# A change to a kernel

A Trainium2 kernel in Tile for eight cores. Each change is traced through the code before it is run; then its result is given, and at the end why.

## The inputs

From the reference program:

~~~python
D_MODEL = 1024
BATCH = 1
SEQ = 512
DEPTH = 1
CONV_WIDTH = 1024
CONV_K = 3
MLSTM_HEADS = 8
MLSTM_DQK = 128
MLSTM_DV = 128
MLSTM_CHUNK = 64
MLSTM_QK_W = MLSTM_HEADS * MLSTM_DQK
MLSTM_V_W = MLSTM_HEADS * MLSTM_DV
RMS_EPS = 1e-6
N_BRANCHES = 2
N_EXPERTS = 64
N_GROUPS = 8
TOPK_GROUPS = 4
GROUP_SCORE_TOPK = 2
TOP_K = 8
D_EXPERT = 256
D_SHARED = 256
ROUTED_SCALE = 2.5
PLE_DIM = 256
ALPHA = (2 * DEPTH) ** 0.25
BETA = (8 * DEPTH) ** -0.25
LN_EPS = 1e-5
IN_WIDTH = 3 * CONV_WIDTH + 2 * MLSTM_QK_W + 2 * MLSTM_V_W + 2 * MLSTM_HEADS + N_BRANCHES * D_MODEL
kernel_name = 'hybrid_conv_mlstm_moe_deepnorm'
_drawn_inputs = setup_float32
def setup_float32(seed: int = 0) -> dict:
    key = jax.random.key(0)
    ks = jax.random.split(key, 32)
    def nrm(k, shape, scale):
        return jax.random.normal(k, shape, jnp.float32) * scale
    H = MLSTM_HEADS
    return {
        'x': nrm(ks[0], (BATCH, SEQ, D_MODEL), 1.0),
        'p': nrm(ks[1], (DEPTH, BATCH, SEQ, PLE_DIM), 1.0),
        'w_in': nrm(ks[2], (DEPTH, D_MODEL, IN_WIDTH), D_MODEL ** -0.5),
        'conv_w': nrm(ks[3], (DEPTH, CONV_K, CONV_WIDTH), CONV_K ** -0.5),
        'b_igate': nrm(ks[4], (DEPTH, H), 0.1),
        'b_fgate': jnp.linspace(3.0, 6.0, H, dtype=jnp.float32)[None, :] + nrm(ks[5], (DEPTH, H), 0.1),
        'mlstm_norm_g': 1.0 + nrm(ks[6], (DEPTH, MLSTM_V_W), 0.02),
        'w_branch_a': nrm(ks[7], (DEPTH, CONV_WIDTH, D_MODEL), BETA * CONV_WIDTH ** -0.5),
        'w_branch_b': nrm(ks[8], (DEPTH, MLSTM_V_W, D_MODEL), BETA * MLSTM_V_W ** -0.5),
        'w_out': nrm(ks[9], (DEPTH, D_MODEL, D_MODEL), BETA * D_MODEL ** -0.5),
        'ln1_g': 1.0 + nrm(ks[10], (DEPTH, D_MODEL), 0.02),
        'ln1_b': nrm(ks[11], (DEPTH, D_MODEL), 0.02),
        'w_router': nrm(ks[12], (DEPTH, D_MODEL, N_EXPERTS), D_MODEL ** -0.5),
        'router_bias': nrm(ks[13], (DEPTH, N_EXPERTS), 0.01),
        'w_exp_gate': nrm(ks[14], (DEPTH, N_EXPERTS, D_MODEL, D_EXPERT), D_MODEL ** -0.5),
        'w_exp_up': nrm(ks[15], (DEPTH, N_EXPERTS, D_MODEL, D_EXPERT), D_MODEL ** -0.5),
        'w_exp_down': nrm(ks[16], (DEPTH, N_EXPERTS, D_EXPERT, D_MODEL), BETA * D_EXPERT ** -0.5),
        'w_sh_gate': nrm(ks[17], (DEPTH, D_MODEL, D_SHARED), D_MODEL ** -0.5),
        'w_sh_up': nrm(ks[18], (DEPTH, D_MODEL, D_SHARED), D_MODEL ** -0.5),
        'w_sh_down': nrm(ks[19], (DEPTH, D_SHARED, D_MODEL), BETA * D_SHARED ** -0.5),
        'w_ple_gate': nrm(ks[20], (DEPTH, D_MODEL, D_MODEL), D_MODEL ** -0.5),
        'w_ple_proj': nrm(ks[21], (DEPTH, PLE_DIM, D_MODEL), BETA * PLE_DIM ** -0.5),
        'ln2_g': 1.0 + nrm(ks[22], (DEPTH, D_MODEL), 0.02),
        'ln2_b': nrm(ks[23], (DEPTH, D_MODEL), 0.02),
    }
def setup_float32(seed=0):
    import zlib
    import numpy as np
    out = dict(_drawn_inputs(seed))
    spreads = {}
    factors = {'b_igate': 64.0, 'mlstm_norm_g': 4.488, 'ln2_g': 7.997, 'ln2_b': 8.225}
    for name, (base, spread) in spreads.items():
        noise = np.random.default_rng([zlib.crc32(name.encode()), seed]).standard_normal(out[name].shape)
        drawn = base * np.exp(spread * noise) if base else spread * noise
        out[name] = __import__('jax').numpy.asarray(drawn.astype(out[name].dtype))
    for name, factor in factors.items():
        out[name] = (out[name] * factor).astype(out[name].dtype)
    return out
def setup_inputs():
    return {k: jnp.asarray(v).astype(jnp.bfloat16) for k, v in setup_float32(0).items()}
~~~

## The kernel

This version passes the check below. Parts that the changes do not touch are left out, as marked.

~~~python
from concourse import mybir
import concourse.bass as bass
from concourse.libnrt import CoreAddress, get_dma_mask_from_physical, logical_to_physical_core_id
ACT = mybir.ActivationFunctionType
ALU = mybir.AluOpType
BF = mybir.dt.bfloat16
F32 = mybir.dt.float32
ALPHA = 2.0 ** 0.25
N_CORES = 8
CAP = 32
LIMIT = CAP
WINDOW = 4000
WOUT_TOP, BEFORE_MX, BEFORE_X1, AFTER_X1 = 6, 2, 7, 2
def input_shard_spec():
    sh = ("core_a", "core_b", "hbm")
    return {
        "conv_w": (None, None, sh),
        "b_igate": (None, sh),
        "b_fgate": (None, sh),
        "mlstm_norm_g": (None, sh),
        "w_branch_a": (None, None, sh),
        "w_branch_b": (None, None, sh),
        "w_exp_gate": (None, sh, None, None),
        "w_exp_up": (None, sh, None, None),
        "w_exp_down": (None, sh, None, None),
        "w_sh_gate": (None, None, sh),
        "w_sh_up": (None, None, sh),
        "w_sh_down": (None, sh, None),
        "w_ple_gate": (None, None, sh),
        "w_ple_proj": (None, None, sh),
    }
def kernel(tc, ins, outs):
    nc = tc.nc
    out = outs[0]
    G = [list(range(N_CORES))]
    pid = nc.sync.partition_id()
    vpid = nc.vector.partition_id()
    def sync_dep(later, earlier, why):
        tc.add_manual_dep(
            later.ins,
            earlier.ins.name,
            mybir.DependencyInfo(mybir.DependencyClass.Sync, mybir.DependencyReason.DATA),
            reason=why,
        )
    with tc.sbuf_pool(name="sb", bufs=1) as sb, tc.psum_pool(name="ps", bufs=8) as psp, tc.manual_schedule():
        def ps(shape, dt=F32, name="ps"):
            return psp.tile(shape, dt, name=name, tag="ps")
        pools = {"cur": sb}
        def P(shape, dt, name, tag=None):
            return sb.tile(shape, dt, name=name, tag=tag or name)
        mixctx = tc.sbuf_pool(name="mix", bufs=1)
        pools["cur"] = mixctx.__enter__()
        def T(shape, dt, name, tag=None, bufs=None):
            kw = {"bufs": bufs} if bufs else {}
            return pools["cur"].tile(shape, dt, name=name, tag=tag or name, **kw)
# ... lines 56 to 63 left out
        col = {CI: 0, CO: 1024, CV: 2048, Q: 3072, K: 4096, V: 5120, O: 6144, M0: 7184, M1: 8208}
        def load_win(b):
            nc.sync.dma_start(
                out=wvg[:, :, 0:128] if b == V else win[:, b],
                in_=ins["w_in"][0, :, bass.ds(pid * 128 + col[b], 128)].rearrange("(k p) c -> p k c", p=128),
            )
# ... lines 70 to 90 left out
        lnp = {}
        def load_ln(nm):
            lnp[nm] = P([128, 512], BF, nm)
            for f in range(2):
                load(lnp[nm][64 * f:64 * f + 64, :], ins[nm][0, 512 * f:512 * f + 512].partition_broadcast(64))
        chain = []
        behind, pending = [], []
        window = [WINDOW]
        def load(out, in_, ns=120):
            d = nc.sync.dma_start(out=out, in_=in_)
            if pending:
                sync_dep(d, pending.pop(), "leave the queue to the exchange")
            total = ns
            for before, ns_before in reversed(chain):
                if total + ns_before > window[0]:
                    sync_dep(d, before, "keep few loads in flight")
                    break
                total += ns_before
            chain.append((d, ns))
        psb = T([128, 4, 256], BF, "psb")
        load(psb[:], ins["p"][0, 0].rearrange("(p t) c -> p t c", t=4), 760)
        wpp = P([128, 2, 128], BF, "wpp")
        load(wpp[:], ins["w_ple_proj"][0].rearrange("(k p) c -> p k c", p=128))
        load_ln("ln1_g")
        load_ln("ln1_b")
        wrb = P([128, 8, 64], BF, "wrb")
        load(wrb[:].rearrange("p (f c) e -> p f c e", f=2), ins["w_router"][0].rearrange("(f p c) e -> p f c e", f=2, c=4), 370)
        rbb = P([64, 64], BF, "rbb")
        load(rbb[:], ins["router_bias"][0].partition_broadcast(64))
        xres = P([128, 512], BF, "xres")
        for f in range(2):
            load(xres[64 * f:64 * f + 64, :], x[0, bass.ds(pid * 64, 64), 512 * f:512 * f + 512])
        wout = P([128, 8, 1024], BF, "wout", tag="big16")
        def load_wout(qs):
            for q in qs:
                load(wout[:, q], ins["w_out"][0, 128 * q:128 * q + 128], 790)
        load_wout(range(WOUT_TOP))
        wpg = P([128, 8, 128], BF, "wpg")
        wsgu = P([128, 2, 8, 32], BF, "wsgu")
        wg = P([128, 8, 8, 256], BF, "wg")
        wu = P([128, 8, 8, 256], BF, "wu")
        wd = P([128, 8, 2, 1024], BF, "wd")
        wsd = P([128, 1024], BF, "wsd")
        todo = []
        for e in range(8):
            for dst, src in ((wg, "w_exp_gate"), (wu, "w_exp_up"), (wd, "w_exp_down")):
                for h in range(2):
                    if dst is wd:
                        todo.append((wd[:, e, h], ins[src][0, e, 128 * h:128 * h + 128]))
                    else:
                        todo.append((dst[:, e, 4 * h:4 * h + 4], ins[src][0, e].rearrange("(p k) c -> p k c", k=8)[:, 4 * h:4 * h + 4]))
        def load_experts(n):
            for _ in range(min(n, len(todo))):
                d, src = todo.pop(0)
                load(d, src, 790)
        marks = P([1, 8], F32, "marks")
        def mark():
            behind.append(nc.gpsimd.memset(marks[:, len(behind) % 8:len(behind) % 8 + 1], 0.0))
            pending.append(behind[-1])
        ident = P([128, 128], BF, "ident")
        identf = P([128, 128], F32, "identf")
        alphaI = P([128, 2, 128], BF, "alphaI")
        trii = P([128, 128], F32, "trii")
        tris = P([128, 128], BF, "tris")
        onesf = P([128, 128], F32, "onesf")
        pair = P([128, 128], F32, "pair")
        iota = P([128, CAP], F32, "iota")
        iota8 = P([1, 8], F32, "iota8")
        nc.gpsimd.iota(iota8[:], pattern=[[1, 8]], base=0, channel_multiplier=0, allow_small_or_imprecise_dtypes=True)
        half_m = P([128, 1], F32, "half_m")
        warm_in = P([128, 512], BF, "warm_in")
# ... lines 162 to 167 left out
        nc.vector.memset(warm_in[:], 0.0)
        nc.gpsimd.memset(half_m[:], -0.5)
        nc.gpsimd.memset(onesf[:], 1.0)
        nc.scalar.preload_act_table_set("natural_log_exp_and_others")
# ... lines 172 to 181 left out
        nc.vector.scalar_tensor_tensor(out=alphaI[:, 1, :], in0=identf[:], scalar=ALPHA, in1=alphaI[:, 0, :], op0=ALU.mult, op1=ALU.subtract)
        def warm(n, cols=512):
            p = ps([128, 512], name="warm")
            for _ in range(n):
                nc.tensor.matmul(out=p[:, 0:cols], lhsT=ident[:], rhs=warm_in[:, 0:cols], start=True, stop=True)
        warm(5)
        def bcast(dst, src, stream=0, **kw):
            with tc.collective(replica_groups=G, shared_outs=[dst], sems=1, stream=stream) as cc:
                inc = cc.remote_dma_broadcast_einops(dst, src, remote_sem=cc.sems[0], **kw)
                cc.wait_inc(cc.sems[0], inc, acquire=[dst])
# ... lines 192 to 231 left out
        po = ps([128, 4, 128])
        def zo(i):
            for k in range(8):
                nc.tensor.matmul(out=po[:, i, :], lhsT=xT[:, k, 128 * i:128 * i + 128], rhs=win[:, O, k, :], start=(k == 0), stop=(k == 7))
# ... lines 236 to 252 left out
        nc.scalar.copy(ogt[:], po[:])
        def zT(b):
            p = ps([128, 512])
            for k in range(8):
                nc.tensor.matmul(out=p[:], lhsT=win[:, b, k, :], rhs=xT[:, k, :], start=(k == 0), stop=(k == 7))
            return p
# ... lines 259 to 262 left out
        D = []
        for i in range(4):
            Di = T([128, 512 - 128 * i], BF, f"D{i}")
            nc.scalar.activation(Di[:], pM[:, 128 * i:512], ACT.Exp, scale=-1.0, bias=av[:, i:i + 1])
            nc.gpsimd.affine_select(out=Di[:, 0:128], in_=Di[:, 0:128], pattern=[[1, 128]], compare_op=ALU.is_ge, fill=0.0, base=0, channel_multiplier=-1)
            D.append(Di)
        cwf = T([128, 3], F32, "cwf")
        nc.gpsimd.tensor_copy(cwf[:], cw[:])
        nc.vector.tensor_tensor(out=u[:, 2:514], in0=zT(CV)[:], in1=cit[:], op=ALU.mult)
        cvt = T([128, 512], F32, "cvt")
        nc.vector.tensor_scalar(out=cvt[:], in0=u[:, 0:512], scalar1=cwf[:, 0:1], scalar2=None, op0=ALU.mult)
        nc.vector.scalar_tensor_tensor(out=cvt[:], in0=u[:, 1:513], scalar=cwf[:, 1:2], in1=cvt[:], op0=ALU.mult, op1=ALU.add)
        nc.vector.scalar_tensor_tensor(out=cvt[:], in0=u[:, 2:514], scalar=cwf[:, 2:3], in1=cvt[:], op0=ALU.mult, op1=ALU.add)
        kT = T([128, 512], BF, "kT")
        nc.vector.tensor_copy(kT[:], zT(K)[:])
        qT = T([128, 512], BF, "qT")
        nc.scalar.mul(qT[:], zT(Q)[:], 128.0 ** -0.5)
        nc.scalar.activation(ogt[:], ogt[:], ACT.Tanh, scale=0.5)
        rbf = P([64, 64], F32, "rbf")
        nc.gpsimd.tensor_copy(rbf[:], rbb[:])
        ng2 = T([128, 128], F32, "ng2")
        nc.gpsimd.tensor_scalar(out=ng2[:], in0=ngb[:], scalar1=0.5, scalar2=None, op0=ALU.mult)
        pco = ps([128, 512])
        def part(p, b, ks):
            for k in ks:
                nc.tensor.matmul(out=p[:], lhsT=win[:, b, k, :], rhs=xT[:, k, :], start=(k == 0), stop=(k == 7))
        part(pco, CO, range(0, 4))
        W = []
        for i in range(4):
# ... lines 292 to 294 left out
            nc.vector.tensor_tensor(out=Wi[:], in0=pS[:], in1=D[i][:], op=ALU.mult)
            W.append(Wi)
        pMt = ps([128, 4])
        for i in range(4):
            nc.tensor.matmul(out=pMt[:, i:i + 1], lhsT=Mr[:, 128 * i:128 * i + 128], rhs=onesf[0:1, 0:1], start=True, stop=True)
        enm = T([128, 4], F32, "enm")
        nc.vector.tensor_tensor(out=enm[:], in0=pMt[:], in1=Fc[:], op=ALU.add)
        nc.scalar.activation(enm[:], enm[:], ACT.Exp, scale=-1.0)
        part(pco, CO, range(4, 8))
        nc.gpsimd.tensor_scalar(out=ogt[:], in0=ogt[:], scalar1=1.0, scalar2=None, op0=ALU.add)
        nc.gpsimd.tensor_tensor(out=ogt[:], in0=ogt[:], in1=ng2[:].unsqueeze(1).to_broadcast([128, 4, 128]), op=ALU.mult)
        pnd = [ps([128, 2, 129]), ps([128, 2, 129])]
        for j in range(4):
            for i in range(j + 1):
                nc.tensor.matmul(out=pnd[j // 2][:, j % 2, :], lhsT=W[i][:, 128 * (j - i):128 * (j - i) + 128], rhs=va[:, i, :], start=(i == 0), stop=(i == j))
        yaT = T([128, 512], BF, "yaT")
        nc.vector.tensor_tensor(out=yaT[:], in0=pco[:], in1=cvt[:], op=ALU.mult)
        ybT = T([128, 512], BF, "ybT", tag="cit")
        gt0 = T([128, 512], BF, "gt0")
        gt1 = T([128, 512], BF, "gt1")
        inc = ccb.remote_dma_broadcast_einops(yaA[:], yaT[:], remote_sem=ccb.sems[0], repeat="R (p k) f -> S (R p) k f", sizes={"k": 8})
        ccb.wait_inc(ccb.sems[0], inc, acquire=[yaA[:]])
        mark()
        load_wout(range(WOUT_TOP, WOUT_TOP + 1))
        pm1 = ps([128, 512])
        part(pm1, M1, range(8))
        ssq = T([128, 4], F32, "ssq")
        junk = T([128, 128], F32, "junk")
        den = T([128, 4], F32, "den")
        t2 = T([128, 4], F32, "t2")
        for h in range(2):
            nc.scalar.activation(den[:, 2 * h:2 * h + 2], pnd[h][:, :, 128], ACT.Abs)
        for j in range(4):
            nc.scalar.activation(junk[:], pnd[j // 2][:, j % 2, 0:128], ACT.Square, scale=128.0 ** -0.5, accum_out=ssq[:, j:j + 1])
        nc.vector.tensor_tensor(out=den[:], in0=den[:], in1=enm[:], op=ALU.max)
        nc.vector.scalar_tensor_tensor(out=t2[:], in0=den[:], scalar=1e-6, in1=den[:], op0=ALU.mult, op1=ALU.mult)
        nc.vector.tensor_tensor(out=t2[:], in0=t2[:], in1=ssq[:], op=ALU.add)
        sc = T([128, 4], F32, "sc")
        nc.gpsimd.tensor_tensor(out=sc[:], in0=t2[:], in1=half_m[:].to_broadcast([128, 4]), op=ALU.pow)
        nc.scalar.activation(gt1[:], pm1[:], ACT.Tanh, scale=0.5)
        pm0 = ps([128, 512])
# ... lines 336 to 350 left out
        inc = ccb.remote_dma_broadcast_einops(ybA, ybT[:], remote_sem=ccb.sems[1], repeat="R (p k) f -> S (R p) k f", sizes={"k": 8})
        ccb.wait_inc(ccb.sems[1], inc, acquire=[ybA])
        cxb.__exit__(None, None, None)
        mxA = T([128, 8, 64], BF, "mxA")
        x1A = P([128, 8, 1024], BF, "x1big", tag="big16b")[:, 0:4, :]
        gA = P([128, 4, 8], BF, "gA")
        cx = tc.collective(replica_groups=G, shared_outs=[mxA[:], x1A, gA[:]], sems=3, stream=1)
        cc = cx.__enter__()
        mark()
        load_wout(range(WOUT_TOP + 1, 8))
        load(wpg[:], ins["w_ple_gate"][0].rearrange("(p k) c -> p k c", k=8), 760)
        load(wsgu[:, 0], ins["w_sh_gate"][0].rearrange("(p k) c -> p k c", k=8), 180)
        load(wsgu[:, 1], ins["w_sh_up"][0].rearrange("(p k) c -> p k c", k=8), 180)
        load_experts(BEFORE_MX)
        for g in (gt0, gt1):
            nc.gpsimd.tensor_scalar(out=g[:], in0=g[:], scalar1=0.5, scalar2=0.5, op0=ALU.mult, op1=ALU.add)
        mxa = T([128, 512], F32, "mxa", tag="f0")
        nc.vector.tensor_tensor(out=mxa[:], in0=gt0[:], in1=pA[:], op=ALU.mult)
        pgb = ps([128, 2, 4, 128], BF)
        for n, nm in enumerate(("ln1_g", "ln1_b")):
            for c in range(4):
                nc.tensor.transpose(out=pgb[:, n, c, :], in_=lnp[nm][:].rearrange("q (p c) -> q c p", c=4)[:, c, :], identity=ident[:])
        gbT = T([128, 2, 4, 2, 64], BF, "gbT", tag="gbT")
        nc.scalar.copy(gbT[:].rearrange("p n c f q -> p (n c f q)"), pgb[:].rearrange("p n c q -> p (n c q)"))
        wrg = P([128, 8, 64], F32, "wrg")
        for f in range(2):
            nc.vector.tensor_tensor(
                out=wrg[:, 4 * f:4 * f + 4, :], in0=wrb[:, 4 * f:4 * f + 4, :],
                in1=gbT[:, 0, :, f, :], op=ALU.mult)
        ph = [ps([128, 256]), ps([128, 256])]
        for h in range(2):
            for f in range(2):
                for n in range(2):
                    nc.tensor.matmul(out=ph[h][64 * f:64 * f + 64, :], lhsT=alphaI[:, n, 64 * f:64 * f + 64], rhs=xres[:, 256 * h:256 * h + 256], start=(n == 0), stop=False)
        mxb = T([128, 512], F32, "mxb", tag="f1")
        mx = T([128, 512], BF, "mx", tag="kT")
        pB = [ps([128, 256]), ps([128, 256])]
        for h in range(2):
            for k in range(8):
                nc.tensor.matmul(out=pB[h][:], lhsT=wb[:, k, :], rhs=ybA[:, k, 256 * h:256 * h + 256], start=(k == 0), stop=(k == 7))
        for h in range(2):
            hs = slice(256 * h, 256 * h + 256)
            nc.vector.tensor_tensor(out=mxb[:, hs], in0=gt1[:, hs], in1=pB[h][:], op=ALU.mult)
            nc.vector.tensor_tensor(out=mx[:, hs], in0=mxa[:, hs], in1=mxb[:, hs], op=ALU.add)
        inc = cc.remote_dma_broadcast_einops(mxA[:], mx[:], remote_sem=cc.sems[0], rearrange="R q (S a) -> S q R a")
        cc.wait_inc(cc.sems[0], inc, acquire=[mxA[:]])
        mark()
        load_experts(BEFORE_X1)
        pT = T([128, 2, 4, 128], BF, "pT")
        ppt = ps([128, 2, 4, 128], BF)
        for kk in range(2):
            for t in range(4):
                nc.tensor.transpose(out=ppt[:, kk, t, :], in_=psb[:, t, 128 * kk:128 * kk + 128], identity=ident[:])
        nc.scalar.copy(pT[:], ppt[:])
        psum_gb = ps([64, 2, 64])
        for n in range(2):
            for f in range(2):
                for c in range(4):
                    nc.tensor.matmul(out=psum_gb[:, n, :], lhsT=gbT[:, n, c, f, :], rhs=wrb[:, 4 * f + c, :], start=(f == 0 and c == 0), stop=(f == 1 and c == 3))
        gbw = P([64, 2, 64], F32, "gbw")
        nc.vector.tensor_scalar(out=gbw[:, 0, :], in0=psum_gb[:, 0, :], scalar1=-1.0, scalar2=None, op0=ALU.mult)
        nc.vector.tensor_copy(gbw[:, 1, :], psum_gb[:, 1, :])
        ppj = ps([128, 4, 128])
        for t in range(4):
            for kk in range(2):
                nc.tensor.matmul(out=ppj[:, t, :], lhsT=pT[:, kk, t, :], rhs=wpp[:, kk, :], start=(kk == 0), stop=(kk == 1))
        ppr = P([128, 4, 128], F32, "ppr")
        nc.scalar.mul(ppr[:], ppj[:], 0.5)
        for h in range(2):
            for k in range(8):
                for f in range(2):
                    lo = 512 * f + 256 * h
                    nc.tensor.matmul(out=ph[h][64 * f:64 * f + 64, :], lhsT=mxA[:, k, :], rhs=wout[:, k, lo:lo + 256], start=False, stop=(k == 7))
        mixctx.__exit__(None, None, None)
        moectx = tc.sbuf_pool(name="moe", bufs=1, reuse_waits="tile")
        pools["cur"] = moectx.__enter__()
        def norm_stats(pin, tagp):
            pmm = ps([128, 2], name="pmm")
            nc.tensor.matmul(out=pmm[:], lhsT=onesf[0:1, :], rhs=eps[:], start=True, stop=False)
            st = T([128, len(pin), 6], F32, tagp + "st")
            for n in range(len(pin)):
                nc.vector.bn_stats(out=st[:, n, :], in_=pin[n])
            mv = T([128, 2], F32, tagp + "mv")
            nc.vector.bn_aggr(out=mv[:], in_=st[:])
            nc.vector.scalar_tensor_tensor(out=mv[:, 1:2], in0=mv[:, 0:1], scalar=mv[:, 0:1], in1=mv[:, 1:2], op0=ALU.mult, op1=ALU.add)
            nc.tensor.matmul(out=pmm[:], lhsT=pair[:], rhs=mv[:], start=False, stop=True)
            mm = T([128, 2], F32, tagp + "mm")
            nc.vector.tensor_copy(mm[:], pmm[:])
            va_ = T([128, 1], F32, tagp + "va")
            nc.vector.scalar_tensor_tensor(out=va_[:], in0=mm[:, 0:1], scalar=mm[:, 0:1], in1=mm[:, 1:2], op0=ALU.mult, op1=ALU.subtract, reverse1=True)
            rs = T([128, 1], F32, tagp + "rs")
            nc.gpsimd.tensor_tensor(out=rs[:], in0=va_[:], in1=half_m[:], op=ALU.pow)
            return mm, rs
        def norm_half(h, c, out, pin, pieces, mm, rs, g, b):
            for n, (c0, w) in enumerate(pieces):
                if c0 // 256 == h:
                    hs = slice(c0, c0 + w)
                    nc.vector.scalar_tensor_tensor(out=c[:, hs], in0=pin[n], scalar=mm[:, 0:1], in1=g[:, hs], op0=ALU.subtract, op1=ALU.mult)
            hs = slice(256 * h, 256 * h + 256)
            nc.vector.scalar_tensor_tensor(out=out[:, hs], in0=c[:, hs], scalar=rs[:], in1=b[:, hs], op0=ALU.mult, op1=ALU.add)
        r1 = T([128, 512], F32, "r1")
        pxt = ps([128, 4, 128])
        xrT = T([128, 4, 128], F32, "xrT")
        pin1 = [ph[0][:], ph[1][:]]
        mm1, rs1 = norm_stats(pin1, "n1")
        for h in range(2):
            nc.scalar.copy(r1[:, 256 * h:256 * h + 256], ph[h][:])
        for c in range(4):
            nc.tensor.transpose(out=pxt[:, c, :], in_=r1[:].rearrange("q (p c) -> q c p", c=4)[:, c, :], identity=identf[:])
        nc.scalar.copy(xrT[:], pxt[:])
        warm(3)
        plg = ps([64, 64])
        for c in range(4):
            for f in range(2):
                nc.tensor.matmul(out=plg[:], lhsT=xrT[:, c, 64 * f:64 * f + 64], rhs=wrg[:, 4 * f + c, :], start=(c == 0 and f == 0), stop=(c == 3 and f == 1))
        c1 = T([128, 512], F32, "n1c")
        x1 = T([128, 512], F32, "x1")
        x1b = T([128, 512], BF, "x1b")
        inc = 0
        for h in range(2):
            hs = slice(256 * h, 256 * h + 256)
            norm_half(h, c1, x1b, pin1, ((0, 256), (256, 256)), mm1, rs1, lnp["ln1_g"], lnp["ln1_b"])
            for f in range(2):
                lo = 512 * f + 256 * h
                inc += cc.remote_dma_broadcast_einops(
                    x1A[:, :, lo:lo + 256], x1b[64 * f:64 * f + 64, hs], remote_sem=cc.sems[1],
                    repeat="R (p t) f -> S (R p) t f", sizes={"t": 4})
        cc.wait_inc(cc.sems[1], inc, acquire=[x1A])
        mark()
        load_experts(AFTER_X1)
        lg = T([64, 64], F32, "lg")
        nc.vector.scalar_tensor_tensor(out=lg[:], in0=gbw[:, 0, :], scalar=mm1[0:64, 0:1], in1=plg[:], op0=ALU.mult, op1=ALU.add)
        nc.vector.scalar_tensor_tensor(out=lg[:], in0=lg[:], scalar=rs1[0:64, :], in1=gbw[:, 1, :], op0=ALU.mult, op1=ALU.add)
        sco = T([64, 64], F32, "sco")
        nc.scalar.activation(sco[:], lg[:], ACT.Tanh, scale=0.5)
        nc.vector.tensor_scalar(out=sco[:], in0=sco[:], scalar1=0.5, scalar2=0.5, op0=ALU.mult, op1=ALU.add)
        sel = T([64, 64], F32, "sel")
        nc.vector.tensor_tensor(out=sel[:], in0=sco[:], in1=rbf[:], op=ALU.add)
        srt = T([64, 8, 8], F32, "srt")
        for g in range(8):
            nc.vector.max(out=srt[:, g, :], in_=sel[:, 8 * g:8 * g + 8])
        gsc = T([64, 8], F32, "gsc")
        nc.vector.tensor_tensor(out=gsc[:], in0=srt[:, :, 0], in1=srt[:, :, 1], op=ALU.add)
        gso = T([64, 8], F32, "gso")
        nc.vector.max(out=gso[:], in_=gsc[:])
        gpen = T([64, 8], F32, "gpen")
        nc.vector.tensor_scalar(out=gpen[:], in0=gsc[:], scalar1=gso[:, 3:4], scalar2=-1.0e30, op0=ALU.is_lt, op1=ALU.mult)
        selm = T([64, 8, 8], F32, "selm")
        nc.vector.tensor_tensor(out=selm[:], in0=sel[:].rearrange("p (g e) -> p g e", g=8), in1=gpen[:].unsqueeze(2).to_broadcast([64, 8, 8]), op=ALU.add)
        top = T([64, 8], F32, "top")
        nc.vector.max(out=top[:], in_=selm[:].rearrange("p g e -> p (g e)"))
        wsel = T([64, 64], F32, "wsel")
        nc.vector.scalar_tensor_tensor(out=wsel[:], in0=selm[:].rearrange("p g e -> p (g e)"), scalar=top[:, 7:8], in1=sco[:], op0=ALU.is_ge, op1=ALU.mult)
        wsum = T([64, 1], F32, "wsum")
        nc.vector.reduce_sum(out=wsum[:], in_=wsel[:], axis=mybir.AxisListType.X)
        wrec = T([64, 1], F32, "wrec")
        nc.vector.reciprocal(wrec[:], wsum[:])
        gat = T([64, 64], BF, "gat")
        nc.vector.tensor_scalar(out=gat[:], in0=wsel[:], scalar1=wrec[:], scalar2=2.5, op0=ALU.mult, op1=ALU.mult)
        inc = cc.remote_dma_broadcast_einops(gA[:], gat[:], remote_sem=cc.sems[2], rearrange="R (p t) (S e) -> S (R p) t e", sizes={"t": 4})
        cc.wait_inc(cc.sems[2], inc, acquire=[gA[:]])
        mark()
        load_experts(6)
        for t in range(4):
            load(wsd[32 * t:32 * t + 32, :], ins["w_sh_down"][0])
        load_ln("ln2_g")
        load_ln("ln2_b")
        load_experts(48)
        cx.__exit__(None, None, None)
        warm(9)
        x1T = T([128, 8, 4, 128], BF, "x1T", tag="c8")
        for t in range(4):
            pt = ps([128, 8, 128], BF)
            for k in range(8):
                nc.tensor.transpose(out=pt[:, k, :], in_=x1A[:, t, :].rearrange("p (d k) -> p k d", k=8)[:, k, :], identity=ident[:])
            nc.vector.tensor_copy(x1T[:, 0:5, t, :], pt[:, 0:5])
            nc.scalar.copy(x1T[:, 5:8, t, :], pt[:, 5:8])
        ppg = ps([128, 4, 128])
        def ple_gate(ts):
            for t in ts:
                for k in range(8):
                    nc.tensor.matmul(out=ppg[:, t, :], lhsT=x1T[:, k, t, :], rhs=wpg[:, k, :], start=(k == 0), stop=(k == 7))
        ple_gate((0,))
        msk = T([128, 4, 8], BF, "msk")
        nc.vector.tensor_scalar(out=msk[:], in0=gA[:], scalar1=0.0, scalar2=None, op0=ALU.is_gt)
        ppos = ps([128, 64])
        nc.tensor.matmul(out=ppos[:, 0:32], lhsT=tris[:], rhs=msk[:].rearrange("p t e -> p (t e)"), start=True, stop=True)
        nc.tensor.matmul(out=ppos[0:1, 32:64], lhsT=ones_b[:], rhs=msk[:].rearrange("p t e -> p (t e)"), start=True, stop=True)
        ple_gate((1, 2))
        GT = T([128, 9, 128], BF, "GT")
        pos = T([128, 32], F32, "pos")
        nc.vector.scalar_tensor_tensor(out=pos[:], in0=ppos[:, 0:32], scalar=1.0, in1=msk[:].rearrange("p t e -> p (t e)"), op0=ALU.add, op1=ALU.mult)
        count = T([1, 32], F32, "count")
        nc.scalar.copy(count[:], ppos[0:1, 32:64])
        S = T([128, 32, CAP], BF, "S")
        SW = T([128, 32, CAP], BF, "SW")
        for t in range(4):
            sl = slice(8 * t, 8 * t + 8)
            nc.vector.tensor_tensor(
                out=S[:, sl, :], in0=iota[:].unsqueeze(1).to_broadcast([128, 8, CAP]),
                in1=pos[:, sl].unsqueeze(2).to_broadcast([128, 8, CAP]), op=ALU.is_equal)
            nc.gpsimd.tensor_tensor(
                out=SW[:, sl, :], in0=S[:, sl, :],
                in1=gA[:, t, :].unsqueeze(2).to_broadcast([128, 8, CAP]), op=ALU.mult)
        xe = P([128, 8, 4, 256], BF, "xe", tag="big16")
        n_ev = 0
        for tp in range(2):
            for k in range(8):
                pg = ps([128, 2, 256])
                for tt in range(2):
                    t = 2 * tp + tt
                    nc.tensor.matmul(out=pg[:, tt, :], lhsT=x1A[:, t, :].rearrange("p (d k) -> p k d", k=8)[:, k, :], rhs=S[:, 8 * t:8 * t + 8, :].rearrange("p e c -> p (e c)"), start=True, stop=True)
                eng = nc.vector.tensor_copy if n_ev % 2 == 1 and n_ev != 15 else nc.scalar.copy
                n_ev += 1
                eng(xe[:, k, 2 * tp:2 * tp + 2, :], pg[:])
        ple_gate((3,))
        plt = T([128, 4, 128], F32, "plt")
        nc.scalar.activation(plt[:], ppg[:], ACT.Tanh, scale=0.5)
        psh = ps([128, 2, 128])
        for gu in range(2):
            for k in range(8):
                for t in range(4):
                    nc.tensor.matmul(out=psh[32 * t:32 * t + 32, gu, :], lhsT=wsgu[:, gu, k, :], rhs=x1T[:, k, t, :], start=(k == 0), stop=(k == 7))
        shs = T([128, 128], F32, "shs")
        nc.scalar.activation(shs[:], psh[:, 0, :], ACT.Silu)
        nc.vector.tensor_tensor(out=GT[:, 8, :], in0=shs[:], in1=psh[:, 1, :], op=ALU.mult)
        nc.vector.scalar_tensor_tensor(out=x1[:], in0=c1[:], scalar=rs1[:], in1=lnp["ln1_b"][:], op0=ALU.mult, op1=ALU.add)
        ple = T([128, 4, 128], BF, "ple")
        nc.vector.scalar_tensor_tensor(out=ple[:], in0=plt[:], scalar=1.0, in1=ppr[:], op0=ALU.add, op1=ALU.mult)
        pleA = T([64, 8, 128], BF, "pleA")
        bcast(pleA[:], ple[:], rearrange="R (S p) t c -> S (p t) R c", sizes={"t": 4})
        oe = P([128, 8, 1024], BF, "oe", tag="big16b")
        r2 = T([128, 512], F32, "r2")
        def gate_up(e):
            pgu = ps([128, 2, 2, 4, CAP])
            for gu, w in ((0, wg), (1, wu)):
                for f in range(2):
                    for k in range(8):
                        nc.tensor.matmul(out=pgu[:, gu, f], lhsT=w[:, e, k, 128 * f:128 * f + 128], rhs=xe[:, k, :, CAP * e:CAP * e + CAP], start=(k == 0), stop=(k == 7))
            sg = T([128, 2, 128], BF, "sg", bufs=2)
            nc.scalar.activation(sg[:], pgu[:, 0].rearrange("p f t c -> p f (t c)"), ACT.Silu)
            hT = T([128, 2, 128], BF, "hT", bufs=2)
            nc.vector.tensor_tensor(out=hT[:], in0=sg[:], in1=pgu[:, 1].rearrange("p f t c -> p f (t c)"), op=ALU.mult)
            return hT
        def down(e, hT):
            for hf in range(2):
                pd = ps([128, 512])
                for f in range(2):
                    nc.tensor.matmul(out=pd[:], lhsT=hT[:, f, :], rhs=wd[:, e, f, 512 * hf:512 * hf + 512], start=(f == 0), stop=(f == 1))
                eng = nc.vector.tensor_copy if hf == 0 else nc.scalar.copy
                eng(oe[:, e, 512 * hf:512 * hf + 512], pd[:])
        def crowded():
            yy = P([128, 4, 1024], F32, "yy", tag="big16")
            gres = T([128, 4, 8], F32, "gres")
# ... lines 605 to 609 left out
            with tc.If(n_over > 0):
# ... lines 611 to 626 left out
                with tc.For_i(0, n_over) as i:
                    e = nc.values_load(which[:, bass.ds(i, 1)], min_val=0, max_val=7)
                    for f in range(2):
                        pgx, pux = banks[2 * f:2 * f + 2]
                        for w, pp in ((wg, pgx), (wu, pux)):
                            for k in range(8):
                                nc.tensor.matmul(out=pp[:], lhsT=w[:, bass.ds(e, 1), k, 128 * f:128 * f + 128].squeeze(1), rhs=x1T[:, k].rearrange("p t c -> p (t c)"), start=(k == 0), stop=(k == 7))
                        nc.scalar.activation(sgx[:], pgx[:], ACT.Silu)
                        nc.vector.tensor_tensor(out=hx[:, :, f].rearrange("p j (t c) -> p t j c", t=4), in0=sgx[:].rearrange("p (t j c) -> p t j c", t=4, j=4), in1=pux[:].rearrange("p (t j c) -> p t j c", t=4, j=4), op=ALU.mult)
                    for j in range(4):
                        for hf in range(2):
                            pd = banks[(2 * j + hf) % 4]
                            for f in range(2):
                                nc.tensor.matmul(out=pd[:], lhsT=hx[:, j, f], rhs=wd[:, bass.ds(e, 1), f, 512 * hf:512 * hf + 512].squeeze(1), start=(f == 0), stop=(f == 1))
                            ys = yy[:, j, 512 * hf:512 * hf + 512]
                            nc.vector.scalar_tensor_tensor(out=ys, in0=pd[:], scalar=g2[:, j, bass.ds(e, 1)], in1=ys, op0=ALU.mult, op1=ALU.add)
                nc.vector.tensor_copy(oe[:, 0:4, :], yy[:])
                nc.vector.memset(GT[:, 0:4, :], 0.0)
                for t in range(4):
                    ts = slice(32 * t, 32 * t + 32)
                    for j in range(4):
                        nc.vector.tensor_copy(GT[ts, j, 32 * j:32 * j + 32], ident[ts, ts])
        prev = gate_up(0)
        for e in range(1, 8):
            cur = gate_up(e)
            if e == 7:
                crowded()
            down(e - 1, prev)
            prev = cur
            if e == 1:
                pGT = ps([128, 8, 128], BF)
                for ee in range(8):
# ... lines 659 to 661 left out
            if e == 2:
                ppl = ps([128, 512])
                for f in range(2):
                    nc.tensor.matmul(out=ppl[64 * f:64 * f + 64, :], lhsT=ident[0:64, 0:64], rhs=pleA[:, 4 * f:4 * f + 4, :].rearrange("p r c -> p (r c)"), start=True, stop=True, tile_position=(0, 64 * f))
                nc.vector.scalar_tensor_tensor(out=r2[:], in0=x1[:], scalar=ALPHA, in1=ppl[:], op0=ALU.mult, op1=ALU.add)
            if e == 3:
                full = T([1, 8], F32, "full")
                nc.vector.tensor_reduce(out=full[:], in_=count[:].rearrange("p (t e) -> p e t", t=4), axis=mybir.AxisListType.X, op=ALU.max)
                over = T([1, 9], F32, "over")
                nc.vector.tensor_scalar(out=over[:, 0:8], in0=full[:], scalar1=LIMIT + 0.5, scalar2=None, op0=ALU.is_gt)
# ... lines 672 to 681 left out
        fin = T([128, 8, 512], BF, "fin", tag="c8")
# ... lines 683 to 685 left out
        for n, (c0, w) in enumerate(pieces):
            py = [ps([128, 2, w], name=f"py{n}{t}") for t in range(4)]
            def cols(a):
                return a.rearrange("p (h f) -> p h f", h=2)[:, :, c0:c0 + w]
            for e in range(9):
# ... lines 691 to 716 left out
        for h in range(2):
            norm_half(h, c2, o2, pin2, pieces, mm2, rs2, lnp["ln2_g"], lnp["ln2_b"])
        for arm in tc.SwitchCoreId([mybir.EngineType.Pool]):
            rank = arm.logical % 8
            chip = [logical_to_physical_core_id(arm.logical - rank + r, arm.node_id_4) for r in range(8)]
            to = CoreAddress.from_physical(chip[0])
            for h in range(2):
                hs = slice(256 * h, 256 * h + 256)
                cc.remote_dma(
                    fin[:, rank, hs], o2[:, hs], remote_sem=cc.sems[4 + h], pid=to.pnc, routing_id=arm.pa.rid,
                    dma_engine_mask=get_dma_mask_from_physical(chip[rank], chip[0]))
            if rank == 0:
                total = sum(get_dma_mask_from_physical(c, chip[0]).bit_count() for c in chip)
                for h in range(2):
                    cc.wait_inc(cc.sems[4 + h], total, acquire=[fin[:, :, 256 * h:256 * h + 256]])
        cx.__exit__(None, None, None)
        with tc.If(pid == 0):
            for h in range(2):
                hs = slice(256 * h, 256 * h + 256)
                for f in range(2):
                    nc.sync.dma_start(
                    out=out[0].rearrange("(r q) (f c) -> q r f c", r=8, f=2)[:, :, f, hs],
                    in_=fin[64 * f:64 * f + 64, :, hs])
        moectx.__exit__(None, None, None)
~~~

## The check

Each version is built for the chip and then run in the instruction-level simulator with its race detector on. The run must end, and the outputs must be finite and agree with the reference within bounds. A version can fail by a data race, a semaphore race, a deadlock, NaN or inf, wrong values, a read of memory that it has not written, or a refusal by the build. The simulator fills memory that was never written with NaN and refuses most reads of bytes that still belong to an earlier tile. Tile gives a tile its slot at its first write; tiles of one tag take their slots in the order in which the code first writes them, while other ready work may be reordered; a deadlock over slots is found when the kernel is built.

## Change 1, to the kernel above

~~~diff
--- before.py
+++ after.py
@@ -10,7 +10,7 @@
 CAP = 32
 LIMIT = CAP
 WINDOW = 4000
-WOUT_TOP, BEFORE_MX, BEFORE_X1, AFTER_X1 = 6, 2, 7, 2
+WOUT_TOP, BEFORE_MX, BEFORE_X1, AFTER_X1 = 7, 2, 7, 3
 def input_shard_spec():
     sh = ("core_a", "core_b", "hbm")
     return {
@@ -111,20 +111,25 @@
         load(psb[:], ins["p"][0, 0].rearrange("(p t) c -> p t c", t=4), 760)
         wpp = P([128, 2, 128], BF, "wpp")
         load(wpp[:], ins["w_ple_proj"][0].rearrange("(k p) c -> p k c", p=128))
-        load_ln("ln1_g")
-        load_ln("ln1_b")
-        wrb = P([128, 8, 64], BF, "wrb")
-        load(wrb[:].rearrange("p (f c) e -> p f c e", f=2), ins["w_router"][0].rearrange("(f p c) e -> p f c e", f=2, c=4), 370)
-        rbb = P([64, 64], BF, "rbb")
-        load(rbb[:], ins["router_bias"][0].partition_broadcast(64))
-        xres = P([128, 512], BF, "xres")
-        for f in range(2):
-            load(xres[64 * f:64 * f + 64, :], x[0, bass.ds(pid * 64, 64), 512 * f:512 * f + 512])
         wout = P([128, 8, 1024], BF, "wout", tag="big16")
         def load_wout(qs):
             for q in qs:
                 load(wout[:, q], ins["w_out"][0, 128 * q:128 * q + 128], 790)
-        load_wout(range(WOUT_TOP))
+        wrb = P([128, 8, 64], BF, "wrb")
+        rbb = P([64, 64], BF, "rbb")
+        xres = P([128, 512], BF, "xres")
+        load_wout((0,))
+        load_ln("ln1_g")
+        load_wout((1,))
+        load_ln("ln1_b")
+        load_wout((2,))
+        load(wrb[:].rearrange("p (f c) e -> p f c e", f=2), ins["w_router"][0].rearrange("(f p c) e -> p f c e", f=2, c=4), 370)
+        load_wout((3,))
+        for f in range(2):
+            load(xres[64 * f:64 * f + 64, :], x[0, bass.ds(pid * 64, 64), 512 * f:512 * f + 512])
+        load_wout((4,))
+        load(rbb[:], ins["router_bias"][0].partition_broadcast(64))
+        load_wout(range(5, WOUT_TOP))
         wpg = P([128, 8, 128], BF, "wpg")
         wsgu = P([128, 2, 8, 32], BF, "wsgu")
         wg = P([128, 8, 8, 256], BF, "wg")
@@ -144,8 +149,8 @@
                 d, src = todo.pop(0)
                 load(d, src, 790)
         marks = P([1, 8], F32, "marks")
-        def mark():
-            behind.append(nc.gpsimd.memset(marks[:, len(behind) % 8:len(behind) % 8 + 1], 0.0))
+        def mark(after=None):
+            behind.append(after or nc.gpsimd.memset(marks[:, len(behind) % 8:len(behind) % 8 + 1], 0.0))
             pending.append(behind[-1])
         ident = P([128, 128], BF, "ident")
         identf = P([128, 128], F32, "identf")
@@ -278,8 +283,6 @@
         qT = T([128, 512], BF, "qT")
         nc.scalar.mul(qT[:], zT(Q)[:], 128.0 ** -0.5)
         nc.scalar.activation(ogt[:], ogt[:], ACT.Tanh, scale=0.5)
-        rbf = P([64, 64], F32, "rbf")
-        nc.gpsimd.tensor_copy(rbf[:], rbb[:])
         ng2 = T([128, 128], F32, "ng2")
         nc.gpsimd.tensor_scalar(out=ng2[:], in0=ngb[:], scalar1=0.5, scalar2=None, op0=ALU.mult)
         pco = ps([128, 512])
@@ -315,7 +318,7 @@
         inc = ccb.remote_dma_broadcast_einops(yaA[:], yaT[:], remote_sem=ccb.sems[0], repeat="R (p k) f -> S (R p) k f", sizes={"k": 8})
         ccb.wait_inc(ccb.sems[0], inc, acquire=[yaA[:]])
         mark()
-        load_wout(range(WOUT_TOP, WOUT_TOP + 1))
+        load_wout(range(WOUT_TOP, 8))
         pm1 = ps([128, 512])
         part(pm1, M1, range(8))
         ssq = T([128, 4], F32, "ssq")
@@ -357,13 +360,14 @@
         cx = tc.collective(replica_groups=G, shared_outs=[mxA[:], x1A, gA[:]], sems=3, stream=1)
         cc = cx.__enter__()
         mark()
-        load_wout(range(WOUT_TOP + 1, 8))
         load(wpg[:], ins["w_ple_gate"][0].rearrange("(p k) c -> p k c", k=8), 760)
         load(wsgu[:, 0], ins["w_sh_gate"][0].rearrange("(p k) c -> p k c", k=8), 180)
         load(wsgu[:, 1], ins["w_sh_up"][0].rearrange("(p k) c -> p k c", k=8), 180)
         load_experts(BEFORE_MX)
         for g in (gt0, gt1):
             nc.gpsimd.tensor_scalar(out=g[:], in0=g[:], scalar1=0.5, scalar2=0.5, op0=ALU.mult, op1=ALU.add)
+        rbf = P([64, 64], F32, "rbf")
+        nc.gpsimd.tensor_copy(rbf[:], rbb[:])
         mxa = T([128, 512], F32, "mxa", tag="f0")
         nc.vector.tensor_tensor(out=mxa[:], in0=gt0[:], in1=pA[:], op=ALU.mult)
         pgb = ps([128, 2, 4, 128], BF)
@@ -391,12 +395,12 @@
         for h in range(2):
             hs = slice(256 * h, 256 * h + 256)
             nc.vector.tensor_tensor(out=mxb[:, hs], in0=gt1[:, hs], in1=pB[h][:], op=ALU.mult)
-            nc.vector.tensor_tensor(out=mx[:, hs], in0=mxa[:, hs], in1=mxb[:, hs], op=ALU.add)
+            last = nc.vector.tensor_tensor(out=mx[:, hs], in0=mxa[:, hs], in1=mxb[:, hs], op=ALU.add)
         inc = cc.remote_dma_broadcast_einops(mxA[:], mx[:], remote_sem=cc.sems[0], rearrange="R q (S a) -> S q R a")
         cc.wait_inc(cc.sems[0], inc, acquire=[mxA[:]])
-        mark()
+        mark(last)
         load_experts(BEFORE_X1)
-        pT = T([128, 2, 4, 128], BF, "pT")
+        pT = P([128, 2, 4, 128], BF, "pT")
         ppt = ps([128, 2, 4, 128], BF)
         for kk in range(2):
             for t in range(4):
@@ -410,12 +414,6 @@
         gbw = P([64, 2, 64], F32, "gbw")
         nc.vector.tensor_scalar(out=gbw[:, 0, :], in0=psum_gb[:, 0, :], scalar1=-1.0, scalar2=None, op0=ALU.mult)
         nc.vector.tensor_copy(gbw[:, 1, :], psum_gb[:, 1, :])
-        ppj = ps([128, 4, 128])
-        for t in range(4):
-            for kk in range(2):
-                nc.tensor.matmul(out=ppj[:, t, :], lhsT=pT[:, kk, t, :], rhs=wpp[:, kk, :], start=(kk == 0), stop=(kk == 1))
-        ppr = P([128, 4, 128], F32, "ppr")
-        nc.scalar.mul(ppr[:], ppj[:], 0.5)
         for h in range(2):
             for k in range(8):
                 for f in range(2):
@@ -453,11 +451,17 @@
         xrT = T([128, 4, 128], F32, "xrT")
         pin1 = [ph[0][:], ph[1][:]]
         mm1, rs1 = norm_stats(pin1, "n1")
+        ppj = ps([128, 4, 128])
+        for t in range(4):
+            for kk in range(2):
+                nc.tensor.matmul(out=ppj[:, t, :], lhsT=pT[:, kk, t, :], rhs=wpp[:, kk, :], start=(kk == 0), stop=(kk == 1))
         for h in range(2):
             nc.scalar.copy(r1[:, 256 * h:256 * h + 256], ph[h][:])
         for c in range(4):
             nc.tensor.transpose(out=pxt[:, c, :], in_=r1[:].rearrange("q (p c) -> q c p", c=4)[:, c, :], identity=identf[:])
         nc.scalar.copy(xrT[:], pxt[:])
+        ppr = P([128, 4, 128], F32, "ppr")
+        nc.scalar.mul(ppr[:], ppj[:], 0.5)
         warm(3)
         plg = ps([64, 64])
         for c in range(4):
@@ -502,18 +506,19 @@
         wsel = T([64, 64], F32, "wsel")
         nc.vector.scalar_tensor_tensor(out=wsel[:], in0=selm[:].rearrange("p g e -> p (g e)"), scalar=top[:, 7:8], in1=sco[:], op0=ALU.is_ge, op1=ALU.mult)
         wsum = T([64, 1], F32, "wsum")
-        nc.vector.reduce_sum(out=wsum[:], in_=wsel[:], axis=mybir.AxisListType.X)
+        last = nc.vector.reduce_sum(out=wsum[:], in_=wsel[:], axis=mybir.AxisListType.X)
         wrec = T([64, 1], F32, "wrec")
         nc.vector.reciprocal(wrec[:], wsum[:])
         gat = T([64, 64], BF, "gat")
         nc.vector.tensor_scalar(out=gat[:], in0=wsel[:], scalar1=wrec[:], scalar2=2.5, op0=ALU.mult, op1=ALU.mult)
         inc = cc.remote_dma_broadcast_einops(gA[:], gat[:], remote_sem=cc.sems[2], rearrange="R (p t) (S e) -> S (R p) t e", sizes={"t": 4})
         cc.wait_inc(cc.sems[2], inc, acquire=[gA[:]])
-        mark()
+        mark(last)
         load_experts(6)
-        for t in range(4):
-            load(wsd[32 * t:32 * t + 32, :], ins["w_sh_down"][0])
+        load(wsd[0:32, :], ins["w_sh_down"][0])
+        load_experts(2)
         load_ln("ln2_g")
+        load_experts(2)
         load_ln("ln2_b")
         load_experts(48)
         cx.__exit__(None, None, None)
@@ -530,13 +535,13 @@
             for t in ts:
                 for k in range(8):
                     nc.tensor.matmul(out=ppg[:, t, :], lhsT=x1T[:, k, t, :], rhs=wpg[:, k, :], start=(k == 0), stop=(k == 7))
-        ple_gate((0,))
+        ple_gate((0, 1))
         msk = T([128, 4, 8], BF, "msk")
         nc.vector.tensor_scalar(out=msk[:], in0=gA[:], scalar1=0.0, scalar2=None, op0=ALU.is_gt)
         ppos = ps([128, 64])
         nc.tensor.matmul(out=ppos[:, 0:32], lhsT=tris[:], rhs=msk[:].rearrange("p t e -> p (t e)"), start=True, stop=True)
         nc.tensor.matmul(out=ppos[0:1, 32:64], lhsT=ones_b[:], rhs=msk[:].rearrange("p t e -> p (t e)"), start=True, stop=True)
-        ple_gate((1, 2))
+        ple_gate((2, 3))
         GT = T([128, 9, 128], BF, "GT")
         pos = T([128, 32], F32, "pos")
         nc.vector.scalar_tensor_tensor(out=pos[:], in0=ppos[:, 0:32], scalar=1.0, in1=msk[:].rearrange("p t e -> p (t e)"), op0=ALU.add, op1=ALU.mult)
@@ -563,7 +568,6 @@
                 eng = nc.vector.tensor_copy if n_ev % 2 == 1 and n_ev != 15 else nc.scalar.copy
                 n_ev += 1
                 eng(xe[:, k, 2 * tp:2 * tp + 2, :], pg[:])
-        ple_gate((3,))
         plt = T([128, 4, 128], F32, "plt")
         nc.scalar.activation(plt[:], ppg[:], ACT.Tanh, scale=0.5)
         psh = ps([128, 2, 128])
@@ -646,6 +650,8 @@
                     ts = slice(32 * t, 32 * t + 32)
                     for j in range(4):
                         nc.vector.tensor_copy(GT[ts, j, 32 * j:32 * j + 32], ident[ts, ts])
+        for t in range(1, 4):
+            nc.gpsimd.tensor_copy(wsd[32 * t:32 * t + 32, :], wsd[0:32, :])
         prev = gate_up(0)
         for e in range(1, 8):
             cur = gate_up(e)
@@ -730,11 +736,11 @@
                 for h in range(2):
                     cc.wait_inc(cc.sems[4 + h], total, acquire=[fin[:, :, 256 * h:256 * h + 256]])
         cx.__exit__(None, None, None)
-        with tc.If(pid == 0):
-            for h in range(2):
+        for h in range(2):
+            with tc.If(pid == 0):
                 hs = slice(256 * h, 256 * h + 256)
                 for f in range(2):
                     nc.sync.dma_start(
-                    out=out[0].rearrange("(r q) (f c) -> q r f c", r=8, f=2)[:, :, f, hs],
-                    in_=fin[64 * f:64 * f + 64, :, hs])
+                        out=out[0].rearrange("(r q) (f c) -> q r f c", r=8, f=2)[:, :, f, hs],
+                        in_=fin[64 * f:64 * f + 64, :, hs])
         moectx.__exit__(None, None, None)
~~~

### Trace

1. The hunks, in order.
 a. Constants: `WOUT_TOP` 6 to 7, `AFTER_X1` 2 to 3.
 b. Early loads: `wout` (tag `big16`) is created sooner, and its slices 0 to 4 alternate with `ln1_g`, `ln1_b`, `wrb`, `xres`, `rbb`.
 c. `mark(after=None)`: an existing instruction may stand in for the Pool memset.
 d. `rbf` and its Pool copy move from after the `ogt` tanh to after the `gt0`/`gt1` ops.
 e. The `wout` remainder is loaded after the first `mark()` as `range(WOUT_TOP, 8)`; the later remainder is removed.
 f. `last` is the second `mx` add; `mark(last)`.
 g. `pT` moves from the mix pool to `sb`.
 h. `ppj` and `ppr` move behind `norm_stats` and the `xrT` copy.
 i. `last = reduce_sum`; `mark(last)` after the gate exchange.
 j. `wsd` is loaded to rows 0:32 only, with other loads interleaved; three Pool copies fill rows 32 to 127.
 k. `ple_gate` is grouped (0,1), (2,3).
 l. The output `tc.If` is split into one per `h`.

2. Is every `wout` slice loaded exactly once? Top: 0, 1, 2, 3, 4, then `range(5, 7)` gives 5 and 6. After the first mark: `range(7, 8)` gives 7. That is eight slices, before the `ph` matmuls that read `wout[:, k, ...]` for k = 0 to 7. `big16` has one slot, and `wout` is still its first tile in the printed code; `xe` and `yy` come later. The nested `load_wout` is defined before its first call, and `wrb`, `rbb`, `xres` exist before their loads.

3. Expert loads: `todo` has 8 × 3 × 2 = 48 entries. The takes are 2, 7, 3, 6, 2, 2, then `load_experts(48)`, clamped by `min(n, len(todo))` to 26. The sum is 48, so no slice is lost.

4. Can the load queue now wait on something that waits on it? `load` gives the next DMA an edge from `pending.pop()`.
 The first changed mark is the `mx` add with h = 1. It needs `mxa`, `gt1`, `pB[1]`, and through them `wb`, `ybA` and gates, all traced earlier. The DMA that takes the edge is the third expert half (index 2), read by no one before `gate_up`. The add needs none of the loads behind it.
 The second is `reduce_sum`, which needs `wsel`, `sco`, `plg`, `rbf`, `ln1` data and `wout`; those loads stand earlier in the queue. The edge lands on expert index 12.
 In `after or memset(...)`, an instruction object with default truth value selects the given one, and `sync_dep` uses `earlier.ins`, which Vector instructions have just as the memset has. `behind` still grows by one, so the memset index `% 8` stays within `marks`.

5. Did the dropped memsets order anything that data needs? They write only `marks`, and no printed line reads it. Their edge text is "leave the queue to the exchange". The exchanged buffers carry `acquire=[mxA[:]]` and `acquire=[gA[:]]` of their own, so the memsets are pacing only.

6. Does the moved `rbf` meet its source and reader? `rbb` is loaded before `load_wout(range(5, WOUT_TOP))`, ahead of any mark, so a Pool copy that waits for it cannot block a memset on which that load depends. The reader is `in1=rbf[:]` in `sel`, much later. `rbf` is in `sb`, so closing the mix pool leaves it alone.

7. `pT`: would the old placement have been read after the mix pool's exit? The moved `ppj` matmuls come after `mixctx.__exit__`, and the diff now has `pT = P(...)`, in `sb`. It is written by `nc.scalar.copy(pT[:], ppt[:])` before the exit. `wpp` is in `sb` as well, and `psb` is last read by the `ppt` transposes, before the exit.
 Space: `pT` is 2 × 4 × 128 × 2 = 2048 bytes per partition. In the mix phase `sb` gains what mix loses. In the moe phase the sum grows by 2048 bytes.
 The printed `sb` tiles come near 149 KiB: 96 KiB of experts, 32 KiB of the two big tags, about 21 KiB of the rest. Printed moe tiles are near 35 KiB plus the unseen ones. Against about 208 KiB usable, as the Trainium skill's SBUF page gives it, the printed tiles fit, though the total cannot be closed exactly.

8. PSUM slots around `ppj`. First writes before: `ppt`, `psum_gb`, `ppj`, `pmm`, `pxt`, warm, `plg`. After: `ppt`, `psum_gb`, `pmm`, `ppj`, `pxt`, warm, `plg`. Live at worst are `ph[0]`, `ph[1]`, `pmm`, `ppj`, warm and one of `pxt` and `plg`: six of eight.
 Could `pxt` wait for a slot that only a later PE instruction frees? `ppt` and `psum_gb` are freed by Scalar and Vector instructions traced earlier, so slots are available. Even if `pxt` had to take the slot of `ph[0]`, that tile's last reads are `r1` and `norm_half`, which need `mm1` and `rs1` and nothing from `pxt`. No cycle forms.
 Scalar order is `r1` copies, `xrT`, then `ppr`. `ppr` needs `ppj`, whose matmuls stand before the transposes on PE. `ppr` is read only at `ple`.

9. Accumulation inside `ppj`: for t = 0 to 3, start at kk = 0 and stop at kk = 1, consecutive on PE. Each column group closes before the next begins, so bits cleared over the bank, as the Trainium skill's PSUM page describes, hit only finished sums. `ph` groups finish before `norm_stats` reads them; `ppj` uses another bank.

10. `ple_gate`: t = 0, 1 before the `ppos` matmuls, t = 2, 3 after; each t runs k = 0 to 7 whole. All four `x1T[:, :, t]` slices are written by the preceding loop. `plt` reads `ppg` after all four. `ppg` frees no later than before.

11. `wsd`: is the Pool copy legal and ordered? Rows 0:32 come from the DMA; `nc.gpsimd.tensor_copy(wsd[32 * t:32 * t + 32, :], wsd[0:32, :])` runs for t = 1, 2, 3. Operands are bf16 SBUF, 32 partitions, starts 0 against 32, 64, 96; no PSUM. Each operand takes its partitions from dim 0, as the SBUF page requires.
 The GPSIMD page warns that a Pool instruction may read stale bytes another core wrote in the preceding Pool instruction. Here all three read only the DMA's rows and write disjoint rows, so no copy feeds another.
 The former content, `w_sh_down[0]` at each 32-row block, is reproduced. The consumer of `wsd` is in lines left out, in the loop over nine slots after the copies; a tracked tile read waits for the Pool writers.

12. Can the Pool copy stall the kernel? It waits for the `wsd` load, which stands behind six expert loads and the `reduce_sum` edge. None of these needs a later Pool instruction; `bcast(pleA...)` is traced before the copies. `crowded` (partly left out) follows the copies and cannot hold them.

13. Output: each `tc.If(pid == 0)` holds two DMAs, f = 0, 1, for one `hs`. Together (h, f) covers four distinct quarters, as before. On core 0 `cc.wait_inc(..., acquire=[fin[:, :, 256*h:...]])` covers each half before the exit. Other cores skip both branches. The indentation change leaves the call intact.

14. Weighing: no count, slot or edge has failed on the printed lines. The riskiest new access is the Pool copy across partition starts; the line `wsd[32 * t:32 * t + 32, :], wsd[0:32, :]`, with a DMA-written source and disjoint destinations, shows that no copy feeds another. The Trainium skill does not say outright that Pool may shift start partitions, and that is the remaining risk. The forecast is a pass.

Verdict before the run: it passes the check (chance of passing: 86 in 100).

### Result

The version passed the check.

## Why change 1 passed

A near version deadlocked:

~~~text
concourse.bass_interp.DeadlockException: Deadlock detected!
Core 0, ins I-684, BassTilePoolBoundary (release boundary of pool mix) from kernel.py::422 deadlocked waiting for instruction I-707, InstMatmult from kernel.py::457 to complete in instruction I-684
Core 0, ins I-684, BassTilePoolBoundary (release boundary of pool mix) from kernel.py::422 deadlocked waiting for instruction I-708, InstMatmult from kernel.py::457 to complete in instruction I-684
Core 0, ins I-684, BassTilePoolBoundary (release boundary of pool mix) from kernels/tile_
~~~

From that version to this one:

~~~diff
--- before.py
+++ after.py
@@ -401,5 +401,5 @@
         mark(last)
         load_experts(BEFORE_X1)
-        pT = T([128, 2, 4, 128], BF, "pT")
+        pT = P([128, 2, 4, 128], BF, "pT")
         ppt = ps([128, 2, 4, 128], BF)
         for kk in range(2):
~~~

The easiest break was `pT`. The change moves the `ppj` matmuls, which read `pT[:, kk, t, :]`, from before `mixctx.__exit__(None, None, None)` to after `norm_stats`. The release of the mix pool waits for every access to its tiles, and here the reads come later. `pT = P([128, 2, 4, 128], BF, "pT")` puts the tile in `sb`, which outlives the mix pool, so the release has nothing of `pT` to wait for. The matmuls' other operand, `wpp`, was in `sb` already, and `psb` is read for the last time by the `ppt` transposes before the release.

The near version kept `pT = T(...)`, and this one line is the whole difference. Its message names I-684, the release boundary of pool mix, waiting for I-707 and I-708, both InstMatmult, with higher ids than the boundary. They are the moved `ppj` matmuls.

The other half of the cycle is likely this: the moe pool reuses the released space, so moe tiles such as `mv` wait for the boundary; the `pmm` matmul on `mv` stands ahead of `ppj` on the tensor queue. In the kernel before the change those reads came before the exit.

The rule comes from the message and the code.

The trace in hindsight. Step 7 decided it: it asks whether `pT` would be read after the mix pool's exit and closes on `pT = P(...)`. It does not say that the failure would be a deadlock.

Recounted: 2 + 7 + 3 + 6 + 2 + 2 + 26 = 48 expert loads, the edges of the changed marks on indices 2 and 12, six PSUM tiles live at worst, 2048 bytes for `pT`.

Step 14 names the Pool copy as the riskiest access; the near run shows that the home of `pT` was a line on which the version could fail. The consumer of `wsd` in step 11 rests on left-out lines, as does the space total in step 7. The pass settles the build's space total, and for the simulator the partition shift; on a chip that shift is not run.

To carry over. When a read is moved past the exit of a tile pool, check that each operand it reads lives in a pool that is still open there; a tile left in the closed pool makes the release wait for work that stands behind it.
